# A change to a kernel

A Trainium2 kernel in Tile. Each change is traced through the code before it is run; then its result is given, and at the end why.

## The inputs

From the reference program:

~~~python
D_MODEL = 1024
BATCH = 1
SEQ = 512
DEPTH = 2
N_A_LAYERS = max(1, DEPTH // 2)
N_B_LAYERS = DEPTH - N_A_LAYERS
SSM_GROUP = 16
SSM_GROUPS = D_MODEL // SSM_GROUP
SSM_STATE = 64
STEP_MIN = 1e-3
STEP_MAX = 1e-1
N_HEADS = 16
QK_NOPE_DIM = 64
QK_ROPE_DIM = 32
QK_DIM = QK_NOPE_DIM + QK_ROPE_DIM
V_DIM = 64
Q_LORA_RANK = 384
KV_LORA_RANK = 256
ROPE_THETA = 10000.0
Q_BLOCK = 128
D_FF = -(-8 * D_MODEL // (3 * 256)) * 256
EPS = 1e-6
NEG_INF = -1e30
HEAD_DIM = 64
D_MIX = D_MODEL
HA = (D_MIX // 2) // (2 * HEAD_DIM)
HB = (D_MIX // 4) // HEAD_DIM
HC = (D_MIX // 4) // HEAD_DIM
WA = HA * 2 * HEAD_DIM
WB = HB * HEAD_DIM
WC = HC * HEAD_DIM
ROT_DIM = HEAD_DIM // 4
ROPE_THETA_2 = 500000.0
LN_EPS = 1e-5
SUBLN_EPS = 1e-5
DEEPNORM_ALPHA = (2 * DEPTH) ** 0.25
DEEPNORM_BETA = (8 * DEPTH) ** -0.25
SPLIT_SIZES = (WA, WA, WA, WA, WB, WB, WB, HB, WB, WC, WC, WC, WC)
VALUE_SEGMENTS = (2, 6, 11)
D_IN = sum(SPLIT_SIZES)
_drawn_inputs = setup_inputs
def setup_inputs(seed=0):
    out = dict(first_inputs(seed))
    for name, value in second_inputs(seed + 1).items():
        if name != "x":
            out[name + "_2"] = value
    return out
def setup_inputs(seed=0):
    import zlib
    import numpy as np
    out = dict(_drawn_inputs(seed))
    spreads = {}
    factors = {'mix_norm': 5.955,
     'ffn_norm': 2.876,
     'ssm_lambda_re': 8.0,
     'ssm_b_re': 3.227,
     'ssm_b_im': 3.226,
     'ssm_c_re': 3.194,
     'ssm_c_im': 3.221,
     'kv_in_norm': 8.0,
     'mla_kv_a_norm': 8.0,
     'mla_k_nope_norm': 8.0,
     'mla_k_rope_norm': 8.0,
     'mla_q_a_norm': 8.0,
     'mla_q_nope_norm': 8.0,
     'mla_q_rope_norm': 8.0,
     'ln_in_g_2': 2.726,
     'b_forget_2': 52.044,
     'lambda_q1_2': 2.934,
     'lambda_k1_2': 2.923,
     'lambda_q2_2': 8.0,
     'lambda_k2_2': 2.732,
     'subln_g_2': 8.0}
    for name, (base, spread) in spreads.items():
        noise = np.random.default_rng([zlib.crc32(name.encode()), seed]).standard_normal(out[name].shape)
        drawn = base * np.exp(spread * noise) if base else spread * noise
        out[name] = jnp.asarray(drawn.astype(out[name].dtype))
    for name, factor in factors.items():
        out[name] = (out[name] * factor).astype(out[name].dtype)
    return out
~~~

## The kernel

This version passes the check below. Parts that the changes do not touch are left out, as marked.

~~~python
import math
import re
from collections import deque
from contextlib import ExitStack
from itertools import chain, cycle
import numpy as np
import concourse.bass as bass
import concourse.tile as tile
from concourse import mybir
F32 = mybir.dt.float32
F32R = mybir.dt.float32r
BF16 = mybir.dt.bfloat16
# ... lines 13 to 16 left out
P = 128
D = 1024
S = 512
NB = S // P
# ... lines 21 to 24 left out
NCH = S // T8
# ... lines 26 to 34 left out
TWO_PI_2 = float(np.float32(np.round((2 * math.pi - 6.28125) * 2.0**21) / 2.0**21))
# ... lines 36 to 38 left out
_COLS = {}
def _col_layout():
    at = 0
# ... lines 42 to 46 left out
    ):
        _COLS[name] = (at, n)
        at += n
    return at
NCOL = _col_layout()
_ROWS = {}
def _row_layout():
    at = 0
    for name, n in (("g_qr", 32), ("g_kr", 32), ("bf0", 4), ("bf1", 4)):
        _ROWS[name] = (at, n)
        at += n
    return at
NROW = _row_layout()
class Plan:
# ... lines 61 to 65 left out
    EVERY_TABLE = (AF.Copy, AF.Identity, AF.Square)
# ... lines 67 to 85 left out
        self.first, self.urgent, self.before = set(), False, 0.0
    def switch(self, close, open):
# ... lines 88 to 99 left out
        self.ops.append((self.NONE, 0.0, 0.0, deps, self.clock, fn, 0.0, 0.0, None))
# ... lines 101 to 109 left out
    def region(ap):
# ... lines 111 to 118 left out
        row = math.prod(t.shape[1:]) * 4 // b
        p, lo = divmod(ap.offset, row)
        hi = lo
        for step, n in pat[1:]:
            lo += min(0, step * (n - 1))
            hi += max(0, step * (n - 1))
        return t.name, p, p + pat[0][1], lo * b, (hi + 1) * b
    def cost(self, eng, name, a, k, out, ins):
        n = max(math.prod(v.shape[1:]) for v in [out] + ins)
        if eng == self.PE:
            m, n = a[1], math.prod(out.shape[1:])
            if name == "transpose":
                t = n * 2 / 2400.0
            elif m.dtype == F32R:
                t = max(n, 256) / 2400.0
            else:
                t = n / 2400.0 * (1 if m.dtype == BF16 else 4)
                if k.get("tile_position") and k["tile_position"][1]:
                    t = 0.016
            return (t + 0.003,) * 2
        if eng == self.DVE:
            t = 0.068 + n / 960.0 + (0.012 if k.get("accum_out") is not None else 0)
            if name in ("tensor_scalar", "scalar_tensor_tensor") and any(v.shape[1:] == (1,) for v in ins):
                t += 0.06
            if name == "tensor_scalar" and out.space != bass.MemoryType.PSUM and n > 64 and all(v.space != bass.MemoryType.PSUM for v in ins):
                t = 0.12 + n / 1920.0
            return t, t
        if eng == self.ACT:
            t = (0.05 if any(v.space == bass.MemoryType.PSUM for v in ins) else 0.10) + n * 0.00083
            t += 0.08 if any(v.shape[1:] == (1,) for v in ins) else 0
            t += 0.10 if k.get("accum_out") is not None else 0
            return t, t
        if eng == self.POOL:
            if a[-1] is ALU.pow:
                t = 0.3 + n * 0.165
            elif name == "memset":
                t = 0.04 + n * 0.0008
            elif name == "affine_select":
                t = 0.05 + n * 0.0015
            else:
                t = 0.15 + n * 0.0021
            return t, t
        by = math.prod(out.shape) * 4
        return 0.45, by / 360e3 * (2 if min(self.run(out), self.run(ins[0])) < 128 else 1)
    @staticmethod
    def run(ap):
        n = 1
        for step, m in reversed(ap.dims[1:] if isinstance(ap, View) else ap.ap):
# ... lines 167 to 170 left out
    def add(self, eng, name, f, a, k, table=None):
        isap = lambda v: isinstance(v, (View, bass.AP))
        outs = [v for v in list(a[:1]) + [k.get("accum_out")] if isap(v)]
        ins = [v for v in list(a[1:]) + [v for x, v in k.items() if x != "accum_out"] if isap(v)]
# ... lines 175 to 180 left out
        reads = [self.region(v) for v in ins if on_chip(v)]
        writes = [self.region(v) for v in outs if on_chip(v)]
        if table is not None:
            if table != self.table or name != "activation":
                self.table = table
                writes.append(("table", 0, 1, 0, 1))
            else:
                reads.append(("table", 0, 1, 0, 1))
# ... lines 189 to 193 left out
        back = {}
# ... lines 195 to 202 left out
        for g in {v.slot.group for v in ins + outs if isinstance(v, View)}:
            lag.update((d, 0.3) for d in g.gate)
            g.used.append(i)
        for r in reads:
            self.mem[r[0]][1].append((r, i))
# ... lines 208 to 211 left out
        hold, done = self.cost(eng, name, a, k, outs[0] if outs else None, ins) if outs else (1.3, 1.3)
        real = lambda v: v.real() if isinstance(v, View) else v
        load, rows, idle = 0.0, 0.0, None
        if eng == self.PE:
            rows = a[1].shape[0] / P
            if name == "matmul" and k["start"] and self.filler is not None:
                idle = self.fillers(a[0], {o for r in writes for o in back[r]})
            load = a[1].shape[-1] / 1200.0 * (0.25 if a[1].dtype == BF16 else 1)
        self.ops.append((eng, hold, done, lag, self.clock,
# ... lines 221 to 226 left out
    def fillers(self, out, deps):
        if len(out.shape) != 2 or out.offset >= math.prod(out.tensor.shape[1:]):
            return None
        z, n, mm = self.filler, min(P, out.shape[1]), self.tensor.real.matmul
        deps = deps | {o for _, o in self.mem[self.region(z)[0]][0]}
        return deps, lambda: mm(out[:, :n], z[:, : out.shape[0]], z[:, :n], start=True, stop=True)
    def emit(self):
        order = self.schedule()
        for i in order:
            n, j = self.fills.get(i, (0, i))
            for _ in range(n):
# ... lines 238 to 240 left out
    def schedule(self):
        ops, N = self.ops, len(self.ops)
        succ = [[] for _ in range(N)]
        for i, o in enumerate(ops):
            for d, lag in o[3].items():
                succ[d].append((i, lag))
        due = [0.0] * N
        for i in range(N - 1, -1, -1):
            eng, hold, done = ops[i][:3]
            due[i] = min((due[s] - done - lag for s, lag in succ[i]), default=1e9)
            if eng == self.PE or not succ[i]:
                due[i] = min(due[i], ops[i][4])
        best = None
        for _ in range(self.ROUNDS):
# ... lines 255 to 267 stand in the diff
            if not left[i]:
                ready[ops[i][0]].append(i)
        order, end, before = [], [0.0] * N, 0.0
        self.fills, recent, work = {}, deque(), 0.0
        wait, places = [len(o[8][0]) if o[8] else 0 for o in ops], {}
        frees = [[] for _ in range(N)]
        for i, o in enumerate(ops):
            for d in o[8][0] if o[8] else ():
                frees[d].append(i)
        while len(order) < N:
            t, e = min((max(free[e], min(at[i] for i in ready[e])), e) for e in range(6) if ready[e])
            if e == self.PE:
                i = min((i for i in ready[e] if at[i] <= t + 1e-9),
                        key=lambda i: (due[i] + self.SWITCH * max(0.0, ops[i][6] - before), i))
                t, before = max(t, free[e] + ops[i][6] - before), ops[i][1]
                while recent and recent[0][0] < t - self.TICK:
                    work -= recent.popleft()[1]
                if t - free[e] > self.FILL + 0.15 and places:
                    j = min(places, key=places.get)
                    back = max(free[e], places[j])
                    n = min(int((t - back - 0.1) / self.FILL), math.ceil((self.FLOOR * self.TICK - work) / self.FILL))
                    if n > 0:
                        self.fills[i] = n, j
# ... lines 291 to 296 stand in the diff
            else:
                i = min((i for i in ready[e] if at[i] <= t + 1e-9), key=lambda i: (due[i], i))
            ready[e].remove(i)
            hold, done = ops[i][1:3]
            if e == self.PE:
                hold, done = hold * rate, done * rate
            free[e], end[i] = t + hold, t + done
            if e == self.SP:
                end[i] = dma = max(t + 1.1, dma) + done
            order.append(i)
            for j in frees[i]:
                wait[j] -= 1
                if not wait[j]:
                    places[j] = end[i] + 0.25
            for s, lag in succ[i]:
                left[s] -= 1
                at[s] = max(at[s], end[i] + lag)
                if not left[s]:
                    ready[ops[s][0]].append(s)
        return order, end
    def backward(self, end, succ):
        ops, N, T = self.ops, len(self.ops), max(end)
        left = [len(s) for s in succ]
        free, at, ready, dma = [0.0] * 6, [0.0] * N, [[] for _ in range(6)], 0.0
        for i in range(N):
            if not left[i]:
                ready[ops[i][0]].append(i)
        start, n = [0.0] * N, 0
        tail = [at[i] + o[2] - o[1] for i, o in enumerate(ops)]
        while n < N:
            t, e = min((max(free[e], min(tail[i] for i in ready[e])), e) for e in range(6) if ready[e])
            i = max((i for i in ready[e] if tail[i] <= t + 1e-9), key=lambda i: (end[i], i))
# ... lines 329 to 331 left out
            if e == self.SP:
                dma = max(at[i], dma) + done
# ... lines 334 to 336 left out
            for d, lag in ops[i][3].items():
                left[d] -= 1
                at[d] = max(at[d], back + lag)
                tail[d] = at[d] + ops[d][2] - ops[d][1]
                if not left[d]:
                    ready[ops[d][0]].append(d)
        return start
class Group:
    def __init__(self, plan, name):
        self.plan, self.name, self.slots, self.used, self.gate = plan, name, [], [], []
    def make(self, shape, dtype, name):
        n = math.prod(shape[1:])
        slot = Slot(self, f"{self.name}_{len(self.slots)}", n, dtype)
        self.slots.append(slot)
        return View(slot, [(n, P), (1, n)], 0, dtype, ()).shaped(shape)
# ... lines 352 to 360 left out
        self.group, self.name, self.n, self.dtype = group, name, n, dtype
class View:
    space = bass.MemoryType.SB
    def __init__(self, slot, dims, offset, dtype, path):
        self.slot, self.dims, self.offset, self.dtype, self.path = slot, dims, offset, dtype, path
        self.shape = tuple(n for _, n in dims)
# ... lines 367 to 380 left out
    def __getitem__(self, key):
        keys = key if isinstance(key, tuple) else (key,)
        dims, off = [], self.offset
        for x, (step, n) in zip(keys, self.dims):
# ... lines 385 to 390 left out
            dims.append((step * s, m))
        return self.step(dims + self.dims[len(keys) :], off, "__getitem__", key)
    def bitcast(self, dtype):
        v = self.step(self.dims, self.offset, "bitcast", dtype)
        v.dtype = dtype
        return v
    def unsqueeze(self, axis):
        return self.step(self.dims[:axis] + [(0, 1)] + self.dims[axis:], self.offset, "unsqueeze", axis)
    def to_broadcast(self, shape):
        return self.step([(s if n == m else 0, m) for (s, n), m in zip(self.dims, shape)], self.offset, "to_broadcast", shape)
    def rearrange(self, pattern, **sizes):
        left, right = ([g.strip("() ").split() for g in re.findall(r"\([^)]*\)|\S+", side)] for side in pattern.split("->"))
        dims = {}
        for names, (step, n) in zip(left, self.dims):
            known = math.prod(sizes.get(x, 1) for x in names)
            for x in reversed(names):
                m = sizes.get(x, n // known)
                dims[x] = (step, m)
                step *= m
        out = [(dims[g[-1]][0], math.prod(dims[x][1] for x in g)) for g in right]
        return self.step(out, self.offset, "rearrange", pattern, **sizes)
    def shaped(self, shape):
        v = self[: shape[0], : math.prod(shape[1:])]
        if len(shape) > 2:
            names = [f"a{i}" for i in range(len(shape) - 1)]
            v = v.rearrange(f"p ({' '.join(names)}) -> p {' '.join(names)}", **dict(zip(names[1:], shape[2:])))
        return v
class Rings:
    def __init__(self, make):
        self.make, self.rings = make, {}
    def tile(self, shape, dtype, name=None, tag=None, bufs=1):
        if tag is None:
            return self.make(shape, dtype, name)
        r = self.rings.setdefault(tag, [0, []])
        k = r[0] % bufs
        r[0] += 1
        n = math.prod(shape[1:])
        if k == len(r[1]):
            r[1].append(self.make([P, n], dtype, f"{tag}_r{k}"))
        t = r[1][k]
        assert t.dtype == dtype, tag
        return t.shaped(shape) if isinstance(t, View) else t[: shape[0], :n]
class Choice:
    def __init__(self, a, b, tags):
        self.a, self.b, self.tags = a, b, tags
    def tile(self, shape, dtype, name=None, tag=None, bufs=1):
        return (self.b if tag in self.tags else self.a).tile(shape, dtype, name, tag, bufs)
class Net:
    def __init__(self, ctx, tc, A, out, dbg=None, stop=None):
# ... lines 440 to 446 left out
        E = ctx.enter_context
# ... lines 448 to 450 left out
        ps = E(tc.tile_pool(name="ps", bufs=1, space=bass.MemoryType.PSUM))
        self.bank = [ps.tile([P, 512], F32, name=f"bank{i}") for i in range(8)]
    def fixed(self, name):
        pool = self.ctx.enter_context(self.tc.tile_pool(name=name, bufs=1))
        return Rings(lambda shape, dtype, name: pool.tile(shape, dtype, name=self.n(name)))
    def n(self, s):
        self.uid += 1
        return f"{s}_{self.uid}"
# ... lines 459 to 465 left out
    def col(self, name, j=0):
        at, _ = _COLS[name]
        return self.cols[:, at + j : at + j + 1]
    def colv(self, name):
        at, n = _COLS[name]
        return self.cols[:, at : at + n]
    def row(self, name, a=0, b=None):
        at, n = _ROWS[name]
        return self.rows[:, at + a : at + (n if b is None else b)]
    def dump(self, name, tiles):
        if name in self.dbg:
            d = self.dbg[name]
            for j, t in enumerate(tiles):
# ... lines 479 to 490 left out
    def warm(self, z):
        self.nc.vector.memset(z, 0.0)
        p = self.psum("o")
        for _ in range(5):
            self.nc.tensor.matmul(p[:, :256], z[:, :P], z[:, :256], start=True, stop=True)
    def load_x(self):
        nc = self.nc
        self.x = []
        for j in range(KC):
            t = self.xp.tile([P, S], F32, name=f"x{j}")
            nc.sync.dma_start(t, self.A["xT"][j])
            self.x.append(t)
# ... lines 503 to 513 left out
    def wconv(self, raw, ncol, gain=None, cuts=1):
# ... lines 515 to 517 left out
        if gain is not None:
            k = gain.shape[-1]
# ... lines 520 to 523 left out
        for c in range(0, ncol, w):
            p = slice(c, c + w)
            nc.scalar.activation(hi[:, p], raw[:, p], AF.Copy)
            nc.vector.tensor_tensor(lo[:, p], raw[:, p], hi[:, p], ALU.subtract)
        return hi, lo
    def split_gain(self, src, hi, lo, g):
        nc = self.nc
        if g is None:
            nc.scalar.activation(hi, src, AF.Copy)
            nc.vector.tensor_tensor(lo, src, hi, ALU.subtract)
        else:
            nc.scalar.activation(hi, src, AF.Copy, scale=g)
            nc.vector.scalar_tensor_tensor(lo, src, g, hi, ALU.mult, ALU.subtract)
    def hilo(self):
        if self.ring is not None:
# ... lines 539 to 550 left out
    def fm_gen(self, wd, mt, xs, evac, gain=None, order=None, w=None):
# ... lines 552 to 555 left out
        for a, k in enumerate(order):
            while callable(xs[k]) and xs[k]() is None:
# ... lines 558 to 563 left out
    def gemm_fm(self, wd, mt, xs, gain=None):
        got = []
        for _ in self.fm_gen(wd, mt, xs, got.append, gain):
            pass
        return got[0]
    def gemm_half(self, wd, mt, xs, h):
# ... lines 570 to 574 left out
        for k, (xh, xl) in enumerate(xs):
# ... lines 576 to 578 left out
    def fm_halves(self, wd, mts, xs):
        ws = [self.wsplit(wd[mt], KC * P) for mt in mts]
        ps = [self.psum("g") for _ in mts]
        for t in HALF:
            for (hi, lo), p in zip(ws, ps):
                for k, (xh, xl) in enumerate(xs):
                    c = slice(k * P, (k + 1) * P)
                    self.mm3(p[:, t], hi[:, c], lo[:, c], xh[:, t], xl[:, t], k == 0, k == KC - 1)
            yield ps
    def later(self, ticks, fn):
        self.deferred.append([ticks, fn])
    def tick(self):
# ... lines 591 to 594 left out
        for _, fn in due:
            fn()
    def flush(self, fill=()):
        for _ in fill:
# ... lines 599 to 601 left out
    def run_steps(self, steps):
        for fn, fill, n in steps:
            fn()
            for _ in range(n):
# ... lines 606 to 608 left out
    def drain(gens):
        for g in gens:
            for _ in g:
                pass
    @staticmethod
    def weave(steps, gens, units):
# ... lines 615 to 618 left out
        for i, st in enumerate(steps):
# ... lines 620 to 624 left out
        for _ in f:
            pass
    def stat_add(self, key, src, j, square=True, eng=None, buf=None):
# ... lines 628 to 637 left out
        if square:
            q = self.xp.tile([P, S], F32, name=self.n("sq"), tag="sq", bufs=1) if buf is None else buf
# ... lines 640 to 648 left out
    def rsqrt(self, out, ms):
        nc, n = self.nc, ms.shape[-1]
# ... lines 651 to 653 left out
        V = nc.vector
        t = self.small(4 if n <= 4 else 16, "nw")[:, :n]
        nc.scalar.activation(out, ms, AF.Ln)
        nc.scalar.activation(out, out, AF.Exp, scale=-0.5)
# ... lines 658 to 665 left out
    def bcast(self, pool, c, bufs=2):
# ... lines 667 to 683 left out
        V = nc.vector
# ... lines 685 to 698 left out
    def v_sincos(self, pool, x, w, keep=None):
# ... lines 700 to 702 left out
        V = nc.vector
# ... lines 704 to 720 left out
        cs = (keep or pool).tile([P, w], F32, name=self.n("vcos"))
# ... lines 722 to 733 left out
    def s5_params(self, pool, prm):
        nc, A = self.nc, self.A
        V, G = nc.vector, nc.gpsimd
# ... lines 737 to 743 left out
        sn, cs = self.v_sincos(pool, th, w)
# ... lines 745 to 841 left out
        V = self.nc.vector
# ... lines 843 to 860 left out
        pp = pool.tile([P, 4, 2, P], F32, name=self.n("P"), tag="s5P", bufs=1)
# ... lines 862 to 905 left out
    def s5_x(self, pool, m, us, pt):
        nc, V, G = self.nc, self.nc.vector, self.nc.gpsimd
# ... lines 908 to 915 left out
        cs, sn = (tab[:, :, a : a + 1].to_broadcast([P, 4, 2, NCH]) for a in range(2))
# ... lines 917 to 966 left out
    def layer0_mix(self, pool):
        nc, tc, A = self.nc, self.tc, self.A
        V, G = nc.vector, nc.gpsimd
# ... lines 970 to 997 left out
        for tag, bufs in (("s5Q", 3),) * 3 + (("s5PT", 2),):
# ... lines 999 to 1017 left out
        self.drain(self.s5_table(pool, i, G) for i in range(2))
# ... lines 1019 to 1124 left out
    def ffn(self, fp, wgu, wdn, xg, after=None, norm=None, nxt=None):
# ... lines 1126 to 1130 left out
        for it, (c0, c1) in enumerate(thirds):
# ... lines 1132 to 1177 left out
    def rope_first(self, pool, keep):
# ... lines 1179 to 1188 left out
        sn, cs = self.v_sincos(pool, ang, NB * 16, keep)
# ... lines 1190 to 1223 left out
    def layer1_mix(self, mh, xs):
        tc, A = self.tc, self.A
        nc = self.nc
        V, G, SC = nc.vector, nc.gpsimd, nc.scalar
# ... lines 1228 to 1231 left out
        vt = mh.tile([P, NB, 3, 256], F32, name="vt")
# ... lines 1233 to 1243 left out
        def load_group(g):
            wkv[g] = self.wsplit(A["w_kvb"][g], 1024)
            for at, n in ((0, 768), (768, 384)):
# ... lines 1247 to 1249 left out
                V.tensor_tensor(l, raw[:, :n], h, ALU.subtract)
        def inv_root(E, y, s):
            n = y.shape[-1]
            if E is G:
# ... lines 1254 to 1264 left out
        def kv_part(g, b, E, bank="g"):
# ... lines 1266 to 1272 left out
            SC.activation(kn, pk[:, 0:256], AF.Copy)
            SC.activation(vt[:, b, g % 3], pk[:, 256:512], AF.Copy, scale=skv[:, b : b + 1])
            SC.activation(sqk, kn, AF.Square, scale=skv[:, b : b + 1])
# ... lines 1276 to 1282 left out
            for e in range(2):
                r = slice(64 * e, 64 * e + 64)
                SC.activation(kt[e][r, slot, t], tp[r, 0:256].rearrange("p (j t) -> p j t", j=2), AF.Copy)
        def q_part(g, b, E):
# ... lines 1287 to 1293 left out
            SC.activation(qr, pq[:, 0:384], AF.Copy)
            SC.activation(sqq, qr, AF.Square, scale=sq[:, b : b + 1])
# ... lines 1296 to 1308 left out
            E.tensor_tensor(d3(ro, 32)[:, :, 0:16], d3(rc, 32)[:, :, 0:16], d3(rs, 32)[:, :, 16:32], ALU.subtract)
# ... lines 1310 to 1317 left out
            SC.activation(qt[0][0:96, slot, t], tp[0:96, 0:256].rearrange("p (j t) -> p j t", j=2),
                          AF.Copy, scale=gq[0:96, 0:1])
# ... lines 1320 to 1334 left out
        for a, f in enumerate((rcos, rsin)):
            for h in range(2):
                V.scalar_tensor_tensor(
                    qcs[:, :, a, 16 * h : 16 * h + 16], f, 1.0 / math.sqrt(96),
                    self.row("g_qr", 16 * h, 16 * h + 16).unsqueeze(1).to_broadcast([P, NB, 16]),
                    ALU.mult, ALU.mult)
        def latent(key, ps, gname, cs):
            for m, p in enumerate(ps):
# ... lines 1343 to 1345 left out
                cs.append((hi, lo))
        def latent_scale(key, nt):
            ps = self.psum("o")
            self.colsum(ps, key)
            m1, m2, s2 = (mh.tile([P, NB], F32, name=self.n(key)) for _ in range(3))
            V.tensor_tensor(m1, ps[:, 0:NB], s1q, ALU.mult)
# ... lines 1352 to 1356 left out
        *_, rp = self.thin(mh, A["w_kr"], 32, self.colv("g_kvin"))
# ... lines 1358 to 1362 left out
        ssk, rk = self.small(), self.small()
# ... lines 1364 to 1366 left out
        self.rsqrt(rk, ssk)
        V.tensor_tensor(kr, kr, rk.unsqueeze(2).to_broadcast([P, NB, 32]), ALU.mult)
        V.tensor_tensor(kr, kr, self.row("g_kr").unsqueeze(1).to_broadcast([P, NB, 32]), ALU.mult)
# ... lines 1370 to 1373 left out
        V.tensor_tensor(kr[:, :, 0:16], kr2[:, :, 0:16], kr3[:, :, 16:32], ALU.subtract)
# ... lines 1375 to 1381 left out
        pq.append(qa(2))
# ... lines 1383 to 1387 left out
        SC.activation(krt[0:32], tp[0:32], AF.Copy)
# ... lines 1389 to 1393 left out
        for at, n in ((0, 768), (768, 384)):
            raw = self.wload(A["w_qb"][0][:, at : at + n], n)
            h, l = (w.rearrange("p a b -> p (a b)")[:, at : at + n] for w in qw[0])
            SC.activation(h, raw[:, :n], AF.Copy)
            V.tensor_tensor(l, raw[:, :n], h, ALU.subtract)
# ... lines 1399 to 1402 left out
        def attend(t):
# ... lines 1404 to 1406 left out
            ps = [self.psum("s") for _ in range(2)]
            for e in range(2):
                r = slice(0, 96) if e == 0 else slice(0, P)
                mm(ps[e][:, :n], qt[e][r, slot, i * P : n], kt[e][r, slot, :n], start=True, stop=True)
            sm = self.small(2, "es")
            e2 = [tk() for _ in range(2)]
            for e in range(2):
                self.softmax_exp(e2[e], ps[e], i, sm[:, e : e + 1])
# ... lines 1415 to 1418 left out
            for e in range(2):
# ... lines 1420 to 1425 left out
                else:
                    SC.activation(o[:, :n], tp[:, :n], AF.Copy)
                pt.append(o)
# ... lines 1429 to 1431 left out
            for j in range(i + 1):
                for e in range(2):
                    h = (2 * pr + e) % 4
                    mm(po[64 * e : 64 * e + 64, i * P : (i + 1) * P],
                       vt[:, j, pr // 2 % 3, h * 64 : h * 64 + 64], pt[e][:, j * P : (j + 1) * P],
# ... lines 1437 to 1455 left out
        self.dump("o1", [h for h, _ in os])
# ... lines 1457 to 1480 left out
    def ln_half(self, pool, h, g, b, hs=None, out=None):
        nc, V, G = self.nc, self.nc.vector, self.nc.gpsimd
# ... lines 1483 to 1486 left out
        for a, (j, src) in enumerate(pairs):
# ... lines 1488 to 1494 left out
        V.tensor_tensor(v, v, m2, ALU.subtract)
        self.rsqrt(c[:, 0:2], v)
        V.tensor_tensor(c[:, 2:4], mu, c[:, 0:2], ALU.mult)
        if h and out is not None:
            nc.behind(self.stored)
        yield
        p = [self.psum("s") for _ in range(2)]
# ... lines 1502 to 1504 left out
        nc.scalar.activation(bc, p[1][:, :256], AF.Copy)
        for m in range(KC):
# ... lines 1507 to 1509 left out
            (G if m in (GS, GT)[h] else V).tensor_tensor(x, x, bc, ALU.subtract)
            bias, gain = self.col(b, m), self.col(g, m)
            if out is not None:
                nc.scalar.activation(x, x, AF.Identity, bias=bias, scale=gain)
# ... lines 1514 to 1517 left out
            nc.scalar.activation(hi, x, AF.Identity, bias=bias, scale=gain)
            (G if m in (GA, GB)[h] else V).tensor_scalar(x, x, gain, bias, ALU.mult, ALU.add)
            V.tensor_tensor(lo, x, hi, ALU.subtract)
    def halves(self, add, order, pool, g, b, hs=None, out=None, nxt=None):
        norm, start = [], None
        for h in range(2):
            for a, m in enumerate((range(KC), order)[h]):
# ... lines 1525 to 1531 left out
        for _ in range(2):
# ... lines 1533 to 1538 left out
    def lambdas(self, bp):
        nc, V = self.nc, self.nc.vector
        lam = bp.tile([P, 2], F32, name="lam")
        sub = bp.tile([P, 2], F32, name="subg")
        lv = bp.tile([P, 2, 2, 2, 64], F32, tag="tk", bufs=7)
        nc.sync.dma_start(lv.rearrange("p a b l d -> p (a b l d)"), self.A["lamv"])
        pr = bp.tile([P, S], F32, tag="tk", bufs=7)[:, :256].rearrange("p (a d) -> p a d", d=64)
# ... lines 1546 to 1548 left out
        e = self.v_exp(bp, sm, 4)
        V.tensor_tensor(lam, e[:, 0:2], e[:, 2:4], ALU.subtract)
        self.nlam, self.sub = [], []
        for l in range(2):
# ... lines 1553 to 1555 left out
            self.nlam.append(lam[:, l : l + 1])
            self.sub.append(sub[:, l : l + 1])
    def block2_layer(self, bp, l, hs, start):
        nc, A = self.nc, self.A
        V, G, SC = nc.vector, nc.gpsimd, nc.scalar
        wf, wv = A[f"w_in2f{l}"], A[f"w_in2v{l}"]
        tk = lambda: bp.tile([P, S], F32, tag="tk", bufs=7)
        rk = lambda: bp.tile([P, S], F32, tag="rk", bufs=3)
        own = lambda dt: bp.tile([P, S], dt, tag="qk", bufs=16)
# ... lines 1565 to 1567 left out
        qk = lambda: (own, shared)[l](F32R)
        self.ring = (None, own)[l]
        vt = [bp.tile([P, NB, 256], F32, tag=f"vt{i}") for i in range(4)]
        tile_ix = {"aq": 0, "ak": 4, "bq": 8, "bk": 10, "cq": 12, "ck": 14, "ag": 16, "bg": 20, "cg": 22}
        fm = lambda name, j: self.gemm_fm(wf, tile_ix[name] + j, hs)
        def vblock(blk):
# ... lines 1574 to 1577 left out
            for b in range(NB):
                self.drain([self.tm_gen(pcs, hs, b, 256, lambda p, b=b: SC.activation(
                    vt[blk][:, b], p[:, :256], AF.Copy))])
                yield
        halves = (slice(0, 64), slice(64, P))
        def split_q(src, sc):
            t = [qk(), qk()]
            for e, r in enumerate(halves):
                SC.activation(t[e][r], src[r], AF.Copy, scale=sc)
                V.scalar_tensor_tensor(t[e][halves[1 - e]], src[r], sc, t[e][r], ALU.mult, ALU.subtract)
            return t
        def split_k(src, E):
            t, low = [qk(), qk()], qk()
            for e, r in enumerate(halves):
                for to in (r, halves[1 - e]):
                    SC.activation(t[e][to], src[r], AF.Copy)
                E.tensor_tensor(low[r], src[r], t[e][r], ALU.subtract)
            return t + [low]
        def scores2(q, k, e, i):
            n, d, r = (i + 1) * P, slice(i * P, (i + 1) * P), halves[e]
# ... lines 1598 to 1601 left out
        def roped(name, j, sc):
            p = fm(name, j)
            x, sw = rk(), rk()
            SC.activation(x, p, AF.Copy, scale=sc)
# ... lines 1606 to 1610 left out
        def gate(dst, p):
            g = bp.tile([P, S], F32, tag="gt", bufs=8)
            SC.activation(g, p, AF.Silu)
            dst.append(g)
# ... lines 1615 to 1620 left out
        ga, gb, gc = [], [], []
        qa, ka, qc, kc, qb, kb = ({} for _ in range(6))
        self.banks(g=(0, 1, 2, 3), s=(4, 5), t=(6,), o=(7,))
        for p in next(start):
            gate(ga, p)
        gate(ga, fm("ag", 3))
        for j in range(2):
            gate(gb, fm("bg", j))
# ... lines 1629 to 1635 stand in the diff
        V.tensor_tensor(z3(zf), bfp[:, 0:128].rearrange("p (b h) -> p b h", h=32)[:, :, 0:4],
                        self.row(f"bf{l}").unsqueeze(1).to_broadcast([P, NB, 4]), ALU.add)
        V.scalar_tensor_tensor(nz, zf, -1.0, zf, ALU.mult, ALU.min)
        SC.activation(nz, nz, AF.Exp)
        SC.activation(nz, nz, AF.Ln, bias=1.0)
        V.tensor_scalar(zf, zf, 0.0, None, ALU.min)
        V.tensor_tensor(lf, zf, nz, ALU.subtract)
        qc[0] = split_q(fm("cq", 0), 0.125)
        kc[0] = split_k(fm("ck", 0), V)
        cp = self.psum("g")
# ... lines 1646 to 1652 stand in the diff
        def values(pr, i, pts, blk):
            if i == 0:
                outs[pr] = self.psum("o")
            po = outs[pr]
            for j in range(i + 1):
                for e in range(2):
                    at = (2 * pr + e) * 64
                    nc.tensor.matmul(po[64 * e : 64 * e + 64, i * P : (i + 1) * P], vt[blk][:, j, at : at + 64],
                                     pts[e][:, j * P : (j + 1) * P], start=j == 0, stop=j == i,
                                     tile_position=(0, 64 * e))
            return outs.pop(pr) if i == NB - 1 else None
        def attend_c(pr, i):
            n, d = (i + 1) * P, slice(i * P, (i + 1) * P)
            pts = []
            for e in range(2):
                p = scores2(qc[pr], kc[pr], e, i)
                z, sp = tk(), tk()
                SC.activation(z[:, :n], p[:, :n], AF.Copy)
                V.tensor_scalar(sp[:, :n], z[:, :n], 30.0, None, ALU.min)
                SC.activation(sp[:, :n], sp[:, :n], AF.Exp)
                SC.activation(sp[:, :n], sp[:, :n], AF.Ln, bias=1.0)
# ... lines 1674 to 1678 left out
                G.tensor_tensor(z[:, :n], z[:, :n], sp[:, :n], ALU.subtract)
                SC.activation(z[:, :n], z[:, :n], AF.Exp)
                G.affine_select(z[:, d], z[:, d], pattern=[[-1, P]], compare_op=ALU.is_gt, fill=0.0, base=0,
                                channel_multiplier=1)
                pts.append(self.transp(bp, z, i, e))
            po = values(pr, i, pts, 3)
            if po is not None:
                V.tensor_tensor(gc[pr], po, gc[pr], ALU.mult)
        sums = {}
        def attend_a(h, i):
# ... lines 1689 to 1692 left out
            ps = [scores2(qa[h], ka[h], e, i) for e in range(2)]
            e1, e2 = (self.softmax_exp(tk(), ps[e], i, sums[h][e][:, i : i + 1]) for e in range(2))
# ... lines 1695 to 1699 left out
            pt, po = self.transp(bp, e1, i, i % 2), outs[h]
            for j in range(i + 1):
                nc.tensor.matmul(po[:, i * P : (i + 1) * P], pt[:, j * P : (j + 1) * P],
                                 vt[h // 2][:, j, h % 2 * P : (h % 2 + 1) * P], start=j == 0, stop=j == i)
            if i < NB - 1:
                return
            on, sq = rk(), rk()
            ss, rs = self.small(), self.small()
            SC.activation(on, outs.pop(h), AF.Copy)
            SC.activation(sq, on, AF.Square)
# ... lines 1710 to 1712 left out
            V.tensor_tensor(r1q, r1, r1, ALU.mult)
            V.tensor_tensor(ss, ss, r1q, ALU.mult)
            V.tensor_scalar(ss, ss, 1.0 / P, LN_EPS, ALU.mult, ALU.add)
            self.rsqrt(rs, ss)
            V.tensor_tensor(rs, rs, r1, ALU.mult)
            o3 = on.rearrange("p (b d) -> p b d", d=P)
            V.tensor_tensor(o3, o3, rs.unsqueeze(2).to_broadcast([P, NB, P]), ALU.mult)
            tp = self.psum("t")
# ... lines 1721 to 1749 stand in the diff
                V.reciprocal(sm, sm)
                V.tensor_scalar(w[:, :n], w[:, :n], sm, None, ALU.mult)
                pts.append(self.transp(bp, w, i, e))
            po = values(pr, i, pts, 2)
            if po is not None:
                V.tensor_tensor(gb[pr], po, gb[pr], ALU.mult)
        vs = [vblock(i) for i in range(3)]
        def half_v(i):
            next(vs[i])
            next(vs[i])
        def cq1():
            qc[1] = split_q(fm("cq", 1), 0.125)
        def ck1():
            kc[1] = split_k(fm("ck", 1), V)
        def aq(h):
            qa[h] = split_q(roped("aq", h, 0.125), 1.0)
# ... lines 1766 to 1783 stand in the diff
        units += [(attend_b, pr, i) for pr in range(2) for i in range(NB)]
        for t, (fn, pr, i) in enumerate(units):
            for b in before.get(t, ()):
                b()
            fn(pr, i)
        for pr in range(2):
            split_y(6 + pr, gb[pr])
        self.banks(g=(0, 1, 2, 3), s=(4, 5), t=(6,), o=(7,))
# ... lines 1792 to 1794 left out
        self.ring = (own, None)[l]
        nxt = [self.hilo() for _ in range(KC)] if l == 0 else None
        def add(m, h):
            if m >= 2:
                x, p = self.x[m][:, HALF[h]], self.gemm_half(wo, m, ys, h)
            elif h == 0:
# ... lines 1801 to 1804 left out
        return self.halves(add, (0, 1, 5, 6, 7, 2, 3, 4), bp, f"ln_g{l}", f"ln_b{l}", hs=nxt, out=self.out if l else None,
                           nxt=None if l else (A["w_in2f1"], range(16, 19)))
    def block2(self, bp, hs):
        nc, tc, A = self.nc, self.tc, self.A
        self.cos2 = bp.tile([P, S], F32, name="cos2")
        self.sin2 = bp.tile([P, S], F32, name="sin2")
        nc.sync.dma_start(self.cos2, A["cos2"])
        nc.sync.dma_start(self.sin2, A["sin2"])
        self.lambdas(bp)
        self.load_mask(bp)
        for l in range(2):
            hs = self.block2_layer(bp, l, *hs)
    def build(self):
# ... lines 1818 to 1827 left out
        def after0(m):
            self.stat_add("n", self.x[m], m)
            xs.append(self.xs_split(m, None))
# ... lines 1831 to 1845 left out
        self.block2(Choice(bl, bh, (None, "qk", "gt")), hs)
        self.nc.switch(["bl", "bh"], [])
        self.nc.emit()
def _fm(w):
    k, m = w.shape
    return np.ascontiguousarray(
        w.reshape(k // P, P, m // P, P).transpose(2, 1, 0, 3).reshape(m // P, P, k))
def _tm(w, n):
    k, m = w.shape
# ... lines 1855 to 1860 left out
def _layout(i):
# ... lines 1862 to 1911 left out
    qb = i["mla_w_q_b"][0].reshape(384, 4, 4, 96)
    qb = np.concatenate([qb[..., :64].reshape(384, 4, 256), qb[..., 64:].reshape(384, 4, 128)], axis=2)
    a["w_qb"] = _tm(qb.reshape(384, 1536), 384)
    a["w_o"] = _fm(i["mla_w_o"][0])
    names = ("aq", "ak", "av", "ag", "bq", "bk", "bv", "bf", "bg", "cq", "ck", "cv", "cg")
    sizes = (512, 512, 512, 512, 256, 256, 256, 4, 256, 256, 256, 256, 256)
    ends = np.cumsum(sizes)
    for l in range(2):
        w = {nm: i["w_in_2"][l][:, e - n : e] for nm, n, e in zip(names, sizes, ends)}
        a[f"w_in2f{l}"] = _fm(np.concatenate([w[n] for n in ("aq", "ak", "bq", "bk", "cq", "ck", "ag", "bg", "cg")], axis=1))
# ... lines 1922 to 1930 left out
    cs, sn = np.ones((64, S), f), np.zeros((64, S), f)
    cs[0:8] = cs[8:16] = np.cos(ang)
    sn[0:8], sn[8:16] = -np.sin(ang), np.sin(ang)
    a["cos2"], a["sin2"] = np.concatenate([cs, cs]), np.concatenate([sn, sn])
# ... lines 1935 to 1938 left out
def _body(tc, A, out, dbg=None, stop=None):
    with ExitStack() as ctx:
        E = mybir.EngineType
        ctx.enter_context(tc.manual_schedule(engines={E.PE, E.DVE, E.Activation, E.Pool, E.SP}))
        Net(ctx, tc, A, out, dbg, stop).build()
def kernel(**inputs):
# ... lines 1945 to 1948 left out
    args = {n: nc.dram_tensor(n, a.shape, mybir.dt.from_np(a.dtype), kind="ExternalInput").ap()
# ... lines 1950 to 1955 left out
~~~

## The check

Each version is built for the chip and then run in the instruction-level simulator with its race detector on. The run must end, and the outputs must be finite and agree with the reference within bounds. A version can fail by a data race, a semaphore race, a deadlock, NaN or inf, wrong values, a read of memory that it has not written, or a refusal by the build. The simulator fills memory that was never written with NaN and refuses most reads of bytes that still belong to an earlier tile. Tile gives a tile its slot at its first write; tiles of one tag take their slots in the order in which the code first writes them, while other ready work may be reordered; a deadlock over slots is found when the kernel is built. The race detector takes semaphore waits and drains, with what follows from them, as order. Queue order serves between TensorE's matmuls and transposes, except in the row-tile case below; on another engine it does not order a compute instruction's write after an earlier compute instruction's read, whatever the distance. It also counts as data races, when nothing orders them, two engines on one PSUM bank and 32-partition quadrant, reads included; two matmuls from different row tiles of one tiling mode into one bank and quadrant; and two Pool instructions in which different Q7 cores both read or both write the same 16 partitions, the cores being counted from each operand's start partition. A wait on an engine's compute instruction covers its earlier compute instructions. Most reads of SBUF or PSUM bytes last written under another tensor's name are refused, padding included.

## Change 1, to the kernel above

~~~diff
--- before.py
+++ after.py
@@ -255,13 +255,16 @@
             for i in self.first:
                 due[i] = i - N
             order, end = self.forward(due, succ)
+            print('%.1f'%max(end),self.cold)
             if best is None or max(end) < best[0]:
                 best = max(end), order, end, self.fills
             due = self.backward(end, succ)
         self.end, self.fills = best[2:]
+        print('fills',sum(n for n,_ in self.fills.values()),len(self.fills))
         return best[1]
     def forward(self, due, succ):
         ops, N = self.ops, len(self.ops)
+        self.cold=[]
         left = [len(o[3]) for o in ops]
         free, at, ready, dma = [0.0] * 6, [0.0] * N, [[] for _ in range(6)], 0.0
         for i in range(N):
@@ -291,6 +294,7 @@
                         recent.append((t, n * self.FILL))
                         work += recent[-1][1]
                 rate = 1.0 if work >= self.DUTY * self.TICK else 2.0
+                if rate>1 and (not self.cold or t-self.cold[-1]>3): self.cold.append(round(t))
                 recent.append((t, ops[i][1] * ops[i][7]))
                 work += recent[-1][1]
                 places.pop(i, None)
@@ -1629,7 +1633,7 @@
         for j in range(2):
             gate(gc, fm("cg", j))
         self.load_exp()
-        cn = bp.tile([P, S], F32, tag="cn", bufs=1)
+        cn = rk()
         *_, bfp = self.thin(bp, A[f"w_bf{l}"], 4)
         zf, lf, nz = (self.small(16) for _ in range(3))
         z3 = lambda v: v.rearrange("p (b h) -> p b h", h=4)
@@ -1646,7 +1650,11 @@
         for b in range(NB):
             nc.tensor.transpose(cp[0:4, b * P : (b + 1) * P], lf[:, b * 4 : b * 4 + 4], self.ident)
         V.tensor_tensor_scan(cn[0:4], self.ones[0:4].to_broadcast([4, S]), cp[0:4], 0.0, ALU.mult, ALU.add)
-        V.tensor_scalar(cn[32:36], cn[0:4], -1.0, None, ALU.mult)
+        cs = bp.tile([P, S], F32R, tag="cn", bufs=1)
+        SC.activation(cs[0:4], cn[0:4], AF.Copy)
+        V.tensor_tensor(cs[32:36], cn[0:4], cs[0:4], ALU.subtract)
+        for a in (0, 32):
+            G.tensor_scalar(cs[64 + a : 68 + a], cs[a : a + 4], -1.0, None, ALU.mult)
         self.drain([vblock(3)])
         self.banks(g=(0, 1), s=(2, 3, 4), t=(5, 6), o=(7,))
         outs = {}
@@ -1721,29 +1729,34 @@
             for b in range(NB):
                 nc.tensor.transpose(tp[:, b * P : (b + 1) * P], on[:, b * P : (b + 1) * P], self.ident)
             V.scalar_tensor_tensor(ga[h], tp, self.sub[l], ga[h], ALU.mult, ALU.mult)
-        def forgetting(p, dst, tiles, j, sc):
-            for e in range(2):
-                t, h = tiles[e], 2 * j + e
-                if e == 0:
-                    SC.activation(t[0:64], p[0:64], AF.Copy, scale=sc)
-                else:
-                    V.tensor_scalar(t[0:64], p[64:P], sc, None, ALU.mult)
-                G.memset(t[64:96], 1.0)
-                if dst is qb:
-                    nc.sync.dma_start(t[65:66], cn[h : h + 1])
-                else:
-                    nc.sync.dma_start(t[64:65], cn[32 + h : 33 + h])
-                dst[h] = t
-        def pieces(v):
-            v = v.rearrange("p b c -> p (b c)")
-            return v[:, 0:S], v[:, S : 2 * S]
+        def extra(t, h, own, row):
+            G.memset(t[64:96], 1.0)
+            for a in range(2):
+                nc.sync.dma_start(t[own + a : own + a + 1], cs[row + 32 * a + h : row + 32 * a + h + 1])
+            return t
+        def forget_q(j):
+            p = fm("bq", j)
+            t = split_q(p, 0.125)
+            for e, r in enumerate(halves):
+                low = extra(qk(), 2 * j + e, 64, 0)
+                SC.activation(low[0:64], p[r], AF.Copy, scale=0.125)
+                qb[2 * j + e] = t[e], low
+        def forget_k(j):
+            p = fm("bk", j)
+            for e, r in enumerate(halves):
+                t, low = qk(), extra(qk(), 2 * j + e, 66, 64)
+                for to in halves:
+                    SC.activation(t[to], p[r], AF.Copy)
+                V.tensor_tensor(low[0:64], p[r], t[r], ALU.subtract)
+                kb[2 * j + e] = t, low
         def attend_b(pr, i):
             n = (i + 1) * P
             pts, ps = [], []
             for e in range(2):
                 h = 2 * pr + e
                 ps.append(self.psum("s"))
-                nc.tensor.matmul(ps[e][:, :n], qb[h][0:66, i * P : n], kb[h][0:66, :n], start=True, stop=True)
+                for a, r in enumerate((P, 68)):
+                    nc.tensor.matmul(ps[e][:, :n], qb[h][a][0:r, i * P : n], kb[h][a][0:r, :n], start=a == 0, stop=a == 1)
             for e in range(2):
                 sm = self.small(1)
                 w = self.softmax_exp(tk(), ps[e], i, sm)
@@ -1766,18 +1779,17 @@
         def ak(h):
             ka[h] = split_k(roped("ak", h, 1.0), G)
         def bk1():
-            p = fm("bk", 1)
             for j in range(2):
                 split_y(j, gc[j])
-            forgetting(p, kb, gc, 1, 1.0)
+            forget_k(1)
             for h in range(4):
                 split_y(2 + h, ga[h])
         before = {0: [cq1], 1: [ck1], 2: [lambda: aq(0)], 3: [lambda: ak(0)], 4: [lambda: half_v(0)],
                   5: [lambda: half_v(0)], 6: [lambda: aq(1)], 7: [lambda: ak(1)], 9: [lambda: aq(2)],
                   10: [lambda: ak(2)], 12: [lambda: half_v(1)], 13: [lambda: half_v(1)], 14: [lambda: aq(3)],
-                  15: [lambda: ak(3)], 17: [lambda: forgetting(fm("bq", 0), qb, pieces(vt[3]), 0, 0.125)],
-                  18: [lambda: forgetting(fm("bk", 0), kb, pieces(vt[0]), 0, 1.0)], 20: [lambda: half_v(2)],
-                  22: [lambda: half_v(2)], 24: [lambda: forgetting(fm("bq", 1), qb, pieces(vt[1]), 1, 0.125)],
+                  15: [lambda: ak(3)], 17: [lambda: forget_q(0)],
+                  20: [lambda: half_v(2), lambda: forget_k(0)],
+                  22: [lambda: half_v(2)], 24: [lambda: forget_q(1)],
                   25: [bk1]}
         units = [(attend_c, pr, i) for pr in range(2) for i in range(NB)]
         units += [(attend_a, h, i) for h in range(4) for i in range(NB)]
~~~

### Trace

1. The diff, hunk by hunk.
- Hunks 1 and 2: `print` lines and the list `self.cold` in the host scheduler; no device instruction.
- Hunk 3: `cn` moves from tag "cn" (bufs=1) to `rk()` (tag "rk", 3 slots, F32 [128,512]).
- Hunk 4: new tile `cs`, F32R, tag "cn". ScalarE writes rows 0:4, VectorE rows 32:36, Pool rows 64:68 and 96:100.
- Hunk 5: `forgetting` and `pieces` go; `extra`, `forget_q` and `forget_k` come. They take tiles from `qk()`, with a Pool memset and SP DMAs from `cs`. `attend_b` issues two matmuls (K=128, K=68) into one "s" bank.
- Hunk 6: `bk1` and the `before` table call the new functions; `forget_k(0)` moves from unit 18 to unit 20.

2. Scheduler hunks. `self.cold=[]` is set at the top of `forward`, before the append and before the print that follows the call. Nothing feeds back into `order`.

3. `cn = rk()`. Does another user of the ring overwrite it early? The scan writes `cn[0:4]`, and the next two instructions are its only readers. Between lie `thin`, `split_q` and `split_k`; the printed ones use `qk()`. The first printed later `rk()` is `roped` at unit 2, after both reads. The body of `thin` is left out.

4. Rows of `cs`. hi(c) sits in 0:4, lo(c) = cn − hi in 32:36, and their negatives in 64:68 (a=0) and 96:100 (a=32). All start partitions are 0, 32, 64 or 96. Both inputs of the VectorE subtract start at partition 0, so they share a quadrant. The Pool operands are SBUF only. Is the Pool pair a race under the Q7 rule? Counted from each operand's start partition, core 0 serves both. The first reads group 0-15 and writes 64-79; the second reads 32-47 and writes 96-111. No 16-partition group is shared. Against the earlier `affine_select` over 128 partitions, the tensors differ. Every row later read (h, 32+h, 64+h, 96+h for h = 0..3) has a writer under the name `cs`.

5. Values of `attend_b`. For h=0, `extra(qk(), 0, 64, 0)` puts hi(c) in row 64 and lo(c) in row 65; rows 66 and 67 stay 1.0. `extra(qk(), 0, 66, 64)` leaves rows 64 and 65 at 1.0, and puts `cs[64]` = −hi in row 66 and `cs[96]` = −lo in row 67. Rows 64:68 therefore contribute c_q − c_k, the same term as the removed code.
- First matmul, e=0: q = [hi; lo] against k = [hi; hi]. For e=1, q = [lo; hi] against the same layout.
- Second matmul: `low[0:64]` holds hi(q) against lo(k).
- `start=a == 0` opens the group once, in its own bank, on the same columns `:n`. Both matmuls start at partition 0, so they are not different row tiles.
- Rows 0:68 of each `low` are all written: 0:64 by ScalarE or VectorE, 64:96 by the memset.

The arithmetic matches.

6. Pressure on the `qk` ring. In `Rings.tile`, `k = r[0] % bufs` hands out the same tile again after 16 calls, with no liveness test. Calls in code order:
- qc0 0,1; kc0 2-4; cq1 5,6; ck1 7-9.
- aq0 10,11; ak0 12-14; aq1 15,16; ak1 17-19; aq2 20,21; ak2 22-24; aq3 25,26; ak3 27-29.
- `forget_q(0)` (unit 17) 30-33; `forget_k(0)` (unit 20) 34-37; `forget_q(1)` (unit 24) 38-41; `forget_k(1)` (unit 25) 42-45.

Victims (call − 16):
- 30-33 replace ak0 and aq1/ak1 tiles, last read in unit 15.
- 34-37 replace 18-21, ak1 and aq2; aq2 is last read in unit 19, which explains the move to 20.
- 38-41 replace ak2 and aq3[0], last read in unit 23.
- In layer 0, 42-45 replace aq3[1] and ak3, also dead.

The b tiles occupy slots 14,15,0,1, then 2-5, 6-9 and 10-13: exactly 16 and distinct. In layer 1, `self.ring = own`, so `split_y` probably draws on `own` while `qk` is `shared`. In layer 0 the ring is None. The definitions of `shared`, `split_y` and `hilo` are left out, so the layer 1 ring depth cannot be tested.

7. Ordering. The memset of rows 64:96 and the DMA into row 64+a are a write-after-write on one tile, which Tile tracks, as it does the ring reuse after the TensorE reads. The old direct uses of `vt` and `gc` as score tiles go, and their waits with them; nothing else printed depended on them. In `bk1`, `fm("bk", 1)` now follows `split_y(j, gc[j])`, and `gc` is complete after unit 7.

8. Legality of the new operands. The removed code ran `G.memset(t[64:96], 1.0)` on F32 tiles (`vt` pieces and `gc`). The new code runs it on `qk()` tiles, which are F32R, with no `bitcast`. This is the first printed memset into F32R, and the Trainium skill does not say whether a memset may write that type.

9. The DMA has a stated rule. The Trainium skill, in "DMA: Bandwidth & Descriptors", states that a cast during a DMA is possible only from the GpSimd queue. It adds that a float32r source is read as float32, so a float32r destination always counts as a cast, and that this restriction is enforced at build time.
- `extra` issues `nc.sync.dma_start(t[own + a : ...], cs[...])` on SP, which is the hardware descriptor path.
- The destination `t` is `qk()`, that is `(own, shared)[l](F32R)`.
- Declaring `cs` as F32R does not avoid the rule: the source is read as float32 and the destination is float32r.
- The removed DMAs went F32 to F32 (`cn` into `vt` pieces or `gc`), so this operand pairing is new.

The first instance is `forget_q(0)` of layer 0, before unit 17: `low[64:65]` from `cs[0:1]`. The printed call has no `bitcast(F32)` on either side. The lines where `Plan` wraps `dma_start` are partly left out.

10. Space. Tag "cn" keeps its [128,512] four-byte size and both rings keep their depth, so nothing grows.

11. Weighing. Values, written rows, PSUM flags and the layer 0 ring all close (steps 4 to 6). The casting DMA on the SP queue does not depend on the schedule and is met when the instructions are built, before any simulation. The memset into F32R just ahead of it would, if refused, fail in the same class. A shallow `shared` ring in layer 1 would give wrong values, but only after a successful build. The forecast is a refusal by the build at the `nc.sync.dma_start` in `extra`.

Verdict before the run: the build refuses it (chance of passing: 20 in 100).

### Result

The version was refused by the build.

~~~text
AssertionError: memset: ap has dtype dt.float32r, which MEMSET cannot write (the compiler back end fails NEFF generation with NCC_IXCG864, an ISA check); memset a float32 bitcast of the access pattern instead, ap.bitcast(dt.float32), which fills it with the constant's float32 bits (a float32r matmul truncates the low 12 mantissa bits of whatever the tile holds)
  line 1955, in _body: Net(ctx, tc, A, out, dbg, stop).build()
  line 1860, in build: self.nc.emit()
  line 239, in emit: self.ops[i][5]()
  line 221, in <lambda>: lambda: f(*[real(v) for v in a], **{x: real(v) for x, v in k.items()}), load, rows, idle))
~~~

## Trying a fix

Step 8 named this fault: the refused `memset` of a `dt.float32r` access pattern is `G.memset(t[64:96], 1.0)` in `extra`. A repair needs float32 views there and, for step 9's cast rule, on both sides of the SP copy; the tiles stay F32R for the matmuls.

~~~diff
--- before.py
+++ after.py
@@ -1731,7 +1731,7 @@
             V.scalar_tensor_tensor(ga[h], tp, self.sub[l], ga[h], ALU.mult, ALU.mult)
         def extra(t, h, own, row):
-            G.memset(t[64:96], 1.0)
+            G.memset(t[64:96].bitcast(F32), 1.0)
             for a in range(2):
-                nc.sync.dma_start(t[own + a : own + a + 1], cs[row + 32 * a + h : row + 32 * a + h + 1])
+                nc.sync.dma_start(t[own + a : own + a + 1].bitcast(F32), cs[row + 32 * a + h : row + 32 * a + h + 1].bitcast(F32))
             return t
         def forget_q(j):
~~~

The memset then writes float32 bits of 1.0, exact in float32r, and the SP copy moves float32 to float32 without a cast. Element size, tile names, regions and ring calls stay the same, so no count or space changes. The remaining risk is a hidden second fault: the depth of `shared` in layer 1 is not printed, and rows of `cs` are now split over three engines. A pass is likelier than not. Chance of passing: 77 in 100.

The patched version passed the check.

The run confirms that with float32 views the build accepts the memset and the copies, and that the outputs pass; the patched version was not run on a chip. The patch cures the fault for the check: the instruction is now a legal one, with no order added and no part of the change given up. The bitcasts on the copy were not tested alone, so their need is not proven. By step 9's rule the destination calls for one.

## Why change 1 failed

The rule comes from the build's message: a memset may not write a float32r access pattern, whatever the constant. Before the change the same line in `forgetting` wrote pieces of `vt` or `gc` tiles, both allocated F32; `qk()` allocates F32R. The constant 1.0 has no low mantissa bits set, so the truncation in the matmul leaves it intact.

On a chip. The build refuses this version, so no program exists and nothing reaches a chip.

The trace in hindsight. The forecast named the wrong instruction: step 11 placed the refusal "at the `nc.sync.dma_start` in `extra`", but the memset was refused. Step 8 had found that operand and left it open; the message settles it. Step 9's casting DMA stays untested, since in `extra` the memset is recorded first and writes the same rows, and the patched version bitcasts both sides of the DMA.

The doubt of step 6 about the ring in layer 1, and step 3's reliance on the left-out `thin`, rested on lines not printed. Step 7 cleared the new order in `bk1` by `gc` alone, without asking whether `split_y` takes a tile that `fm("bk", 1)` still reads. The patched version keeps that order, the `cn = rk()` and the ring calls, and passes the check, so none of the three hid a fault that the check finds. Step 4 dismissed the `affine_select` because "the tensors differ", but the check's rule goes by partitions and not by tensors. Core 0 reads partitions 32-47 in the second Pool instruction and core 2 reads them in a 128-partition one, so the pair needs an order, which the trace did not look for. The patched version keeps these instructions and passes.

To carry over. When a change moves existing writes onto a tile of another dtype, follow the tile back to its allocation and test every writer in execution order: a memset cannot write a float32r access pattern, and a DMA into one counts as a cast, which only the GpSimd queue may do. A bitcast of the written pattern to float32 lifts the first limit, and the second where the source pattern is float32 too.
